# A change to a kernel

A Trainium2 kernel in raw Bass. Each change is traced through the code before it is run; then its result is given, and at the end why.

## The inputs

From the reference program:

~~~python
D_MODEL = 2048
BATCH = 1
SEQ = 256
DEPTH = 1
HEAD_DIM = 128
GRID_W = 64
Q_BLOCK = 128
EPS = 1e-6
A_HEADS = D_MODEL // (2 * HEAD_DIM)
A_KV_HEADS = A_HEADS // 4
A_GROUP = A_HEADS // A_KV_HEADS
A_ROPE_THETA = 10000.0
AXIAL_DIM = HEAD_DIM // 2
B_VDIM = 2 * HEAD_DIM
B_HEADS = D_MODEL // (2 * B_VDIM)
PARTIAL_ROPE_DIM = HEAD_DIM // 4
PARTIAL_ROPE_THETA = 500000.0
A_Q = A_HEADS * HEAD_DIM
A_KV = A_KV_HEADS * HEAD_DIM
B_QK = B_HEADS * 2 * HEAD_DIM
B_V = B_HEADS * B_VDIM
D_IN = A_Q + 2 * A_KV + 2 * B_QK + B_V
D_MIX = A_Q + B_V
D_FF = 5632
DEPTH_2 = 2
CTX_LEN = 256
POOL_WIDTH = D_MODEL // 4
CONV_WIDTH = D_MODEL // 4
NA_WIDTH = D_MODEL - POOL_WIDTH - CONV_WIDTH
MIX_WIDTH = POOL_WIDTH + NA_WIDTH + CONV_WIDTH
POOL_WINDOWS = (2, 4, 8, 16)
POOL_GROUP = POOL_WIDTH // len(POOL_WINDOWS)
NA_HEAD_DIM = 64
NA_HEADS = NA_WIDTH // NA_HEAD_DIM
NA_KH = 8
NA_KW = 16
ROPE_THETA = 10000.0
CONV_K = 31
NORM_EPS = 1e-6
LN_EPS = 1e-5
OFF_A_V = 0
def setup_inputs(seed=0):
    out = dict(first_inputs(seed))
    for name, value in second_inputs(seed + 1).items():
        if name != "x":
            out[name + "_2"] = value
    return out
def setup_inputs(seed=0):
    import zlib
    import numpy as np
    out = dict(_drawn_inputs(seed))
    spreads = {}
    factors = {'ffn1_norm': 5.081,
     'mix_norm': 3.025,
     'a_q_norm': 8.0,
     'a_k_norm': 8.0,
     'b_q_norm': 4.934,
     'b_k_norm': 4.578,
     'b_subln': 5.887,
     'ffn2_norm': 8.0,
     'out_norm': 2.875,
     'ctx_2': 2.794,
     'b_mod_2': 8.0,
     'norm_g_2': 8.0,
     'pool_scale_2': 4.243,
     'na_rpb_2': 24.703,
     'conv_dw_b_2': 57.762,
     'conv_ln_g_2': 42.021,
     'conv_ln_b_2': 64.0,
     'conv_pw_b_2': 60.247,
     'final_norm_g_2': 21.201}
    for name, (base, spread) in spreads.items():
        noise = np.random.default_rng([zlib.crc32(name.encode()), seed]).standard_normal(out[name].shape)
        drawn = base * np.exp(spread * noise) if base else spread * noise
        out[name] = __import__('jax').numpy.asarray(drawn.astype(out[name].dtype))
    for name, factor in factors.items():
        out[name] = (out[name] * factor).astype(out[name].dtype)
    return out
~~~

## The kernel

This version passes the check below. Parts that the changes do not touch are left out, as marked.

~~~python
from contextlib import ExitStack
import numpy as np
import concourse.bass as bass
from concourse import mybir
F32 = mybir.dt.float32
F32R = mybir.dt.float32r
ACT = mybir.ActivationFunctionType
ALU = mybir.AluOpType
AX = mybir.AxisListType.X
P = 128
D = 2048
KT = D // P
L = 256
CH = 512
# ... lines 15 to 23 left out
GRID = 64
NB = 192
# ... lines 26 to 34 left out
KH = D // 2
MODS = 96
def rope_tables():
    t = np.arange(L, dtype=np.float32)
    rows, cols = np.floor(t / GRID).astype(np.float32), (t % GRID).astype(np.float32)
# ... lines 40 to 43 left out
    def pair(dim):
        r, c = table(rows, dim, 10000.0), table(cols, dim, 10000.0)
# ... lines 46 to 63 left out
def bias_rows(rpb):
# ... lines 65 to 71 left out
    b = np.where((k_col >= first) & (k_col < first + 16), b, np.float32(-1e30))
    rows = np.zeros(rpb.shape[:2] + (2, P, NB), np.float32)
    rows[..., 0:P] = b.reshape(rpb.shape[:2] + (2, P, P))
    return np.ascontiguousarray(rows.transpose(0, 3, 1, 2, 4).reshape(rpb.shape[0], P, NA_H, 2 * NB))
# ... lines 76 to 82 stand in the diff
            tg_lo ss_made var_made sd_made const_in rows_in cols_made cols_taken gate_act dve_step
             x_in0 x_in1 x_in2 x_in3 sq_made oh_hi oh_lo rope_in roped qk_ss qk_sd cg_done cg_taken s_done m_ready p_made pn_made
# ... lines 85 to 91 stand in the diff
        top = [base]
        def at(name, offset, shape, dt=F32):
            top[0] = max(top[0], base + offset + 4 * int(np.prod(shape[1:])))
            return nc.alloc_sbuf_tensor_at(name, shape, dt, offset=base + offset)
        K1 = 1024
# ... lines 97 to 100 left out
        Q = 96 * K1
        h1 = [at("h1_hi", H, [P, KT, L], F32R), at("h1_lo", H + 16 * K1, [P, KT, L], F32R)]
        x1 = at("x1", H + 48 * K1, [P, 2, D])
# ... lines 104 to 130 left out
        x4 = at("x4", Q, [P, 4, D])
# ... lines 132 to 141 left out
        pdT = at("pdT", Q + 52 * K1, [P, 4, 2 * L])
        gatb = at("gatb", Q + 48 * K1, [P, 2, D])
        fgain = at("fgain", Q + 64 * K1, [P, D])
        yT = at("yT", Q + 64 * K1, [P, 4, 2, YW])
# ... lines 146 to 152 stand in the diff
        vw1 = at("vw1", Q + 99 * K1, [P, 2 * CH])
        vw2 = [at("vw2a", Q + 103 * K1, [P, CH]), at("vw2b", Q + 81 * K1, [P, CH])]
        pr = at("pr", H + 8 * K1, [P, 4, CH])
# ... lines 156 to 170 left out
        ident = keep("ident", [P, P])
# ... lines 172 to 179 left out
        mG = keep("mG", [P, 2, 2, KT])
# ... lines 181 to 191 left out
        mx = keep("mx", [P, 2, 2])
# ... lines 193 to 199 left out
        ones = keep("ones", [P, P])
# ... lines 201 to 206 left out
        cgw = ctx.enter_context(nc.psum_tensor("cgw", [P, 2, CH], F32))
        cg = [cgw[:, i, :] for i in range(2)]
        phases = {}
        total = [0, 0, 0, 0, 0]
        def phase(name, pieces, taken, groups, fulls=0, turns=None):
            phases[name] = Phase(*total)
            for k, n in enumerate((pieces, taken, groups, fulls, groups if turns is None else turns)):
# ... lines 214 to 232 left out
        for ly in range(2):
# ... lines 234 to 237 left out
            phase(f"mx{ly}", 0, 0, 16, 0, 8)
# ... lines 239 to 250 left out
        def now(table, s):
            return [table.index(s)] if s in table else []
# ... lines 253 to 274 left out
        def wait(eng, name, value):
            if not isinstance(value, int) or value > 0:
                eng.wait_ge(S[name], value)
        def spot(g):
            m, q = divmod(g, 4)
            return 2 * m + q % 2, q // 2
# ... lines 281 to 292 stand in the diff
            return (cg[0], cg[1], tp[0], tp[1])[t] if ly == 0 else tp[t]
        def taps_of(ly, p):
            if p >= 64:
                return (32 + p,) if p < 96 else ()
# ... lines 297 to 331 left out
        def hi_piece(act, g):
# ... lines 333 to 335 left out
            wait(act, "pieces_used", g + 1 - RING)
            act.activation(hi[:, g % RING, :], raw_piece(g), ACT.Copy).then_inc(S["hi_made"], 1)
# ... lines 338 to 348 left out
        def chunk_pieces(pe, src, nt, p0, kts, bank, free, after=None, before=None, apart=False, between=None):
# ... lines 350 to 393 left out
        def bank_done(eng, ph, nt, c, t, kts=16):
# ... lines 395 to 439 left out
        def mod_load(eng, n):
            wait(eng, "mod_done", n - 1)
# ... lines 442 to 447 left out
        def _(sp):
            def unit(g, src):
                wait(sp, "lo_made", 4 * ((g - RING) // 2) + g % 2 + 3 if g >= RING else 0)
# ... lines 451 to 488 left out
            for ly in range(2):
# ... lines 490 to 497 left out
                for k, (c, _) in enumerate(CA):
                    if k == 2:
                        wait(sp, "acc_taken", phases[f"ca{ly}"].taken)
# ... lines 501 to 505 left out
                for nm_, c0, n_, _ in SEGS[ly]:
                    if nm_ == "k":
                        sp.wait_ge(S["tg_lo"], ph.groups)
# ... lines 509 to 514 left out
                sp.dma_start(x4[:, 0:2, :], xs_v).then_inc(S["x4r_in"], 16)
                if ly == 0:
                    sp.dma_start(x4[:, 2:4, :], ctx_v).then_inc(S["x4r_in"], 16)
                load_wide(wout2[ly], phases[f"o2{ly}"], 0, 4, True)
            sp.wait_ge(S["y1_made"], 1)
            sp.dma_start(out_v[:, 1], x4[:, 1]).then_inc(S["y_out"], 16)
        @block.scalar
        def _(act):
            def consts():
                act.dma_start(ident[:], a["ident"]).then_inc(S["const_in"], 16)
# ... lines 525 to 542 left out
            def x_hi(ph, v, c):
                for f in range(2):
                    act.wait_ge(S["tp_done"], ph.groups + 2 * c + f + 1)
# ... lines 546 to 636 left out
            def exps(q):
# ... lines 638 to 642 left out
                rows, sums = p_rows(q)
# ... lines 644 to 659 left out
            def head_square(pos, t, h):
# ... lines 661 to 664 left out
                act.activation(sqj[:, n % 2, n // 2 % 4 * HD:(n // 2 % 4 + 1) * HD], qk_src(pos, t)[:, h * HD:(h + 1) * HD],
                               ACT.Square, accum_out=qss[:, t, col:col + 1]).then_inc(S["hq_made"], 1)
            def at1_side(s):
# ... lines 668 to 682 left out
                for g in now(T_AT, s - 5):
                    act.wait_ge(S["tq_done"], g + 1)
                    c0 = TG[g][2]
                    act.activation(qkT[:, c0:c0 + 2, :], cg[TG[g][3]][:].rearrange("p (k n) -> p k n", n=L),
                                   ACT.Copy).then_inc(S["tq_taken"], 1)
# ... lines 688 to 698 left out
                for h in now((155, 156, 166, 167), s):
                    act.wait_ge(S["tp_done"], g0 + h + 1)
                    act.activation(oT_hi[:, 8 + 2 * h:10 + 2 * h, :], cg[h % 2][:].rearrange("p (k n) -> p k n", n=L),
                                   ACT.Copy).then_inc(S["tg_hi"], 1)
# ... lines 703 to 712 left out
            for i in range(LOOK, 64 + LOOK):
                hi_piece(act, phases["o1"].pieces + i)
                at1_side(9 * 16 + i)
                if i == 35:
                    act.wait_ge(S["hq_made"], 52)
# ... lines 718 to 722 left out
            def second_lap(j):
# ... lines 724 to 733 left out
                if j == 31:
                    act.wait_ge(S["rs_made"], norms[0])
            u_hi = gate_up(phases["g2"], 1, second_lap)
            x_w = [0]
            def w_squares(c, t):
                x_w[0] += 1
                act.wait_ge(S["w_made"], x_w[0])
# ... lines 741 to 765 left out
            def last_product_square(t):
                act.wait_ge(S["w_made"], 7 + t)
# ... lines 768 to 775 left out
            def ca0_side(c, j):
# ... lines 777 to 780 left out
                if j in (5, 7):
                    t = (5, 7).index(j)
                    act.wait_ge(S["rs_made"], 5)
# ... lines 784 to 803 left out
            for ly in range(2):
                nt = NT[ly]
                z_side = (ca0_side, ca1_side)[ly]
                def ca_side(c, j, ly=ly, nt=nt, z_side=z_side):
                    z_side(c, j)
                    ph = phases[f"ca{ly}"]
                    if c in (2, 4) and 5 <= j < 5 + nt:
                        act.wait_ge(S["acc_taken"], ph.taken + c * nt)
                        t = j - 5
                        if c == 2:
                            act.activation(ca[:, 1, t], ca[:, 1, t], ACT.Sigmoid).then_inc(S["sig_made"], 1)
                        else:
                            act.activation(ca[:, 4, t], ca[:, 4, t], ACT.Silu).then_inc(S["ag_made"], 1)
                    if c == 3 and j in (2, 3, 8, 9):
# ... lines 818 to 821 left out
                        act.activation(yT[:, k, 0:nt // 2, PAD:PAD + L].rearrange("p s (r n) -> p s r n", r=4),
                                       tp[k % 2][:, 0:nt * P].rearrange("p (s n r) -> p s r n", r=4, n=GRID),
                                       ACT.Copy).then_inc(S["yt_taken"], 1)
                    if (c, j) in pool_places(ly)[1]:
                        g = pool_places(ly)[1].index((c, j))
                        act.wait_ge(S["pl_done"], 4 * ly + g + 1)
                        act.activation(pdT[:, g, 0:nt * P], cg[g % 2][:, 0:nt * P], ACT.Copy).then_inc(S["pl_taken"], 1)
# ... lines 829 to 831 left out
                def gate_c(c, j, ly=ly, nt=nt):
                    if c == 0 and 5 <= j < 5 + nt:
                        act.wait_ge(S["acc_taken"], phases[f"ca{ly}"].taken + 5 * nt)
                        act.activation(gC[:, j - 5], ca[:, 2, j - 5], ACT.Silu).then_inc(S["gc_made"], 1)
                k0 = 4 if ly else 0
                def turn_columns(c, ly=ly, nt=nt):
                    act.wait_ge(S["conv_step"], 132 * ly + 129 + c)
                    act.activation(by_columns(c, nt).rearrange("p (s n r) -> p s r n", r=4, n=GRID),
                                   cv[:, c, 0:nt * P].rearrange("p (s r n) -> p s r n", r=4, n=GRID),
                                   ACT.Copy).then_inc(S["cv_turned"], 1)
# ... lines 842 to 848 left out
                def gates(c, nt=nt, ly=ly):
# ... lines 850 to 852 left out
                def take_k(p, cgs=cgs):
                    act.wait_ge(S["cg_done"], cgs + 2 * p + 2)
                    act.activation(Tk[p % 2][:], cg[1][:], ACT.Copy).then_inc(S["cg_taken"], 1)
                def g_side(c, j, ly=ly, nt=nt):
# ... lines 857 to 860 left out
                    if p == 15:
                        act.wait_ge(S["z_made"], (5 if ly else 0) + 1)
                        act.activation(sv[:, 0:nt], sv[:, 0:nt], ACT.Sqrt).then_inc(S["cf_sd"], 1)
                    if p == 22:
                        gates(0)
# ... lines 866 to 874 left out
                gates(1)
# ... lines 876 to 887 left out
                def na_pt(u):
                    act.wait_ge(S["pt_done"], u0 + u + 1)
                    act.wait_ge(S["o_done"], 12 + v0 + max(u // 2 - 1, 0))
                    w = NK if kinds[u % U][1] < 2 else 2 * L
                    act.activation(pt[:, u % 4, 0:w], tp[u % 2][:, 0:w], ACT.Copy).then_inc(S["pt_taken"], 1)
# ... lines 893 to 912 left out
                def o_hi(n, ly=ly, nt=nt):
                    ph, dst = phases[f"mx{ly}"], hT[0][:, kt_of(n), 0:nt * P]
                    if n in O_TURNED:
                        k = O_TURNED.index(n)
                        act.wait_ge(S["tp_done"], ph.turns + k + 1)
                        act.activation(dst, o_bank(nt, k), ACT.Copy).then_inc(S["tg_hi"], 1)
                    else:
                        act.wait_ge(S["o_taken"], o_total(ly + 1))
                        act.activation(tok_tiles(dst), head_rows(nt, n), ACT.Copy).then_inc(S["tg_hi"], 1)
# ... lines 922 to 931 stand in the diff
                        if j == 5 + 2 * (t // 2) + t % 2:
                            act.wait_ge(S["acc_taken"], phases[f"o2{ly}"].taken + nt * (c - 1) + t + 1)
                            square(sqj2[:, t % 2], x4[:, t, (c - 1) * CH:c * CH], ssp[:, t, c - 1:c])
# ... lines 935 to 938 left out
                    if c == 3 and j == 14:
                        act.activation(zs[:, 5:6], ones[:, 0:1], ACT.Sqrt)
# ... lines 941 to 943 left out
                def last_sums(ly, nt):
                    for t in range(2):
                        act.wait_ge(S["acc_taken"], phases[f"o2{ly}"].taken + 3 * nt + t + 1)
                        square(sqj2[:, t], x4[:, t, 3 * CH:D], ssp[:, t, 3:4])
# ... lines 948 to 953 left out
            act.wait_ge(S["rs_made"], norms[0])
            act.wait_ge(S["w_made"], x_w[0] + 8)
            act.activation(x4[:, 0], x4[:, 0], ACT.Copy, scale=zs[:, 0:1]).then_inc(S["y_made"], 1)
            act.wait_ge(S["y_made"], 1)
            act.dma_start(out_v[:, 0], x4[:, 0]).then_inc(S["y_out"], 16)
            act.wait_ge(S["y_out"], 32)
        @block.vector
        def _(dve):
# ... lines 962 to 964 left out
            def group_lo(g, dst, dst_hi, src):
                dve.wait_ge(S["tg_hi"], g + 1)
                dve.tensor_tensor(dst, src, dst_hi, ALU.subtract).then_inc(S["tg_lo"], 1)
            def sum_squares(nt):
# ... lines 969 to 972 left out
                dve.tensor_scalar(rs[:, 0:nt], ss[:, 0:nt], 1.0 / D, EPS, ALU.mult, ALU.add).then_inc(S["var_made"], 1)
            def reciprocal_root(nt):
                dve.wait_ge(S["sd_made"], norms[0])
                dve.reciprocal(rs[:, 0:nt], sd[:, 0:nt]).then_inc(S["rs_made"], 1)
            def x_lo(ph, v, c):
                for f in range(2):
                    dve.wait_ge(S["tg_hi"], ph.groups + 2 * c + f + 1)
# ... lines 980 to 984 left out
                    ins.then_inc(S["tg_lo"], 1)
            def modulation(ly, c):
# ... lines 987 to 991 left out
                dve.tensor_tensor(mG[:, ly, c], mod[:, 2 * KT:3 * KT], bmod[:, b0 + 2 * KT:b0 + 3 * KT], ALU.add)
                link(dve.tensor_tensor(mA[:, c], mod[:, KT:2 * KT], bmod[:, b0 + KT:b0 + 2 * KT], ALU.add))
                dve.scalar_tensor_tensor(out=mA[:, c], in0=mA[:, c], scalar=1.0, in1=vec[:, (3 + ly) * KT:(4 + ly) * KT],
                                         op0=ALU.add, op1=ALU.mult).then_inc(S["mods_made"], 1)
# ... lines 996 to 999 left out
            def z_reciprocal(a, b):
                norms[0] += 1
                dve.wait_ge(S["sd_made"], norms[0])
                dve.reciprocal(zs[:, a:b], zs[:, a:b]).then_inc(S["rs_made"], 1)
            def z_diag(a, n, at=0):
                dve.wait_ge(S["rs_made"], norms[0])
                dve.tensor_tensor(sdg[:, at:at + n], ident[:].unsqueeze(1).broadcast_to([P, n, P]),
                                  zs[:, a:a + n].unsqueeze(2).broadcast_to([P, n, P]), ALU.mult).then_inc(S["s_diag"], 1)
            def z_full(ph, src, n, streams):
                f0 = ph.fulls + later(streams)
                wait(dve, "tg_lo", ph.groups - ph.fulls + f0 + n - 1)
                cols = slice(streams[0] * L, (streams[-1] + 1) * L)
                dve.tensor_tensor(tm2[:, n % 2, cols], src[:, kt_of(n), cols], cg[int(streams == (1,))][:, cols], ALU.mult)\
                   .then_inc(S["tg_full"], 1)
            def z_lo(ph, n, streams):
                kt = kt_of(n)
                dve.wait_ge(S["tg_hi"], ph.groups + later(streams) + n + 1)
                for who in streams:
                    cols = slice(who * L, (who + 1) * L)
                    ins = dve.scalar_tensor_tensor(out=hT[1][:, kt, cols], in0=tm2[:, n % 2, cols],
                                                   scalar=mB[:, who, kt:kt + 1], in1=hT[0][:, kt, cols].bitcast(F32),
                                                   op0=ALU.add, op1=ALU.subtract)
                ins.then_inc(S["tg_lo"], 1)
            def mod_part(n):
# ... lines 1024 to 1026 left out
                wait(dve, "mod_done", n)
# ... lines 1028 to 1033 left out
            def gate_up(ph, gates, ly, extra):
# ... lines 1035 to 1038 left out
                for c in range(FC):
# ... lines 1040 to 1047 left out
                    for t in range(2):
                        dve.wait_ge(S["gate_act"], gates + 2 * c + t + 1)
# ... lines 1050 to 1093 left out
            dve.memset(ones[:], 1.0).then_inc(S["cols_taken"], 1)
# ... lines 1095 to 1107 left out
            def first_lap(j):
# ... lines 1109 to 1114 left out
                if j == 30:
                    reciprocal_root(2)
                    dve.wait_ge(S["rs_made"], norms[0])
# ... lines 1118 to 1124 left out
            def i1_side(c, j):
# ... lines 1126 to 1131 left out
                if j == 14:
                    reciprocal_root(2)
                    dve.wait_ge(S["rs_made"], norms[0])
            def proj_take(pos, t):
                if t == 0 and 3 <= pos <= 6:
                    dve.wait_ge(S["tq_done"], (2, 5, 7, 9)[pos - 3])
# ... lines 1138 to 1197 left out
            def normalise(q):
                dve.wait_ge(S["p_made"], q + 1)
                rows, sums = p_rows(q)
# ... lines 1201 to 1313 left out
                dve.tensor_tensor(xv, acc[2 * (c % 2) + t][:], xv, ALU.add).then_inc(S["acc_taken"], 1)
# ... lines 1315 to 1336 left out
                dve.tensor_tensor(v, v, gain, ALU.mult).then_inc(S["w_made"], 1)
            def d2_side(c, j):
# ... lines 1339 to 1347 left out
                if c == 3 and j == 32:
                    z_sums(4, 6, 4)
                    dve.tensor_scalar(zv[:, 4:6], zv[:, 4:6], 1.0 / D, EPS, ALU.mult, ALU.add).then_inc(S["var_made"], 1)
# ... lines 1351 to 1353 left out
                if c == 3 and j == 43:
                    down_take(phases["d2"], 3, 0)
                    dve.wait_ge(S["og_in"], 16 * 4)
                    last_product(0)
            def last_product(t):
                wait(dve, "acc_taken", phases["n40"].taken - 1 + t)
                dve.tensor_tensor(cst[:, t], x1[:, t, 3 * CH:D], ogc[:], ALU.mult).then_inc(S["w_made"], 1)
# ... lines 1361 to 1371 left out
            dve.wait_ge(S["sbc_done"], 2)
# ... lines 1373 to 1387 left out
            def ca1_side(c, j):
# ... lines 1389 to 1396 left out
                if p == 4:
                    bank_done(dve, phases["o20"], 4, 3, 3)
                    dve.tensor_tensor(tm3[:], acc[3][:], gatb[:, 1, 3 * CH:D], ALU.mult).then_inc(S["tmp_made"], 1)
                    dve.wait_ge(S["tmp_made"], 16)
                    xv = x4[:, 3, 3 * CH:D]
                    dve.tensor_tensor(xv, tm3[:], xv, ALU.add).then_inc(S["acc_taken"], 1)
# ... lines 1403 to 1410 left out
                for n in ctx_kts(p + 1):
                    if n == 0:
                        dve.wait_ge(S["sbc_done"], 4)
# ... lines 1414 to 1417 left out
            for ly in range(2):
# ... lines 1419 to 1422 left out
                    dve.tensor_copy(ca[:, CA[i][1], t], acc[first_bank(nt, i) + t][:]).then_inc(S["acc_taken"], 1)
                z_side = (ca0_side, ca1_side)[ly]
                def ca_side(c, j, ly=ly, nt=nt, z_side=z_side):
                    z_side(c, j)
                    if c == 2 and 8 <= j < 8 + nt:
                        t = j - 8
                        dve.wait_ge(S["sig_made"], 4 * ly + t + 1)
# ... lines 1430 to 1434 left out
                    if c == 4 and j in ((9, 10, 14, 15) if ly == 0 else (14, 15)):
# ... lines 1436 to 1439 left out
                        dve.wait_ge(S["ag_made"], 4 * ly + t + 1)
# ... lines 1441 to 1447 left out
                def rope(c, j, ly=ly):
                    p, r = divmod(16 * c + j - LOOK, 4)
                    xv = qkvg[:, 0:2, 0:2, p * P:(p + 1) * P]
                    if r == 0:
                        dve.wait_ge(S["na_in"], 32 * (ly + 1))
                        wait(dve, "st_dve", 8 * ly + p)
# ... lines 1454 to 1463 left out
                    else:
                        dve.wait_ge(S["rot_made"], 3 * (8 * ly + p + 1))
                        dve.tensor_tensor(xv, rot[:, 0], rot[:, 1], ALU.add).then_inc(S["st_dve"], 1)
# ... lines 1467 to 1477 left out
                def conv_gate(t, ly=ly, nt=nt):
                    if t == 0:
                        dve.wait_ge(S["gc_made"], 4 * ly + nt)
# ... lines 1481 to 1497 left out
                def conv_end(c, j, ly=ly, nt=nt):
# ... lines 1499 to 1508 left out
                    if p == 17:
                        dve.wait_ge(S["cf_sd"], ly + 1)
# ... lines 1511 to 1513 left out
                for nm_, c0, n_, snt in SEGS[ly]:
# ... lines 1515 to 1521 left out
                    def take4(i, t, c0=c0, nm_=nm_, snt=snt):
                        bank = acc[first_bank(snt, i + (nm_ == "q")) + t]
                        dve.tensor_copy(qkvg[:, c0 // 2, t, bass.ds(i * CH, CH)], bank[:]).then_inc(S["acc_taken"], 1)
# ... lines 1525 to 1528 left out
                dve.wait_ge(S["acc_taken"], phases[f"mx{ly}"].taken)
                cg0 = 12 + 16 * ly
                G = U // 2
                def na_max(u):
# ... lines 1533 to 1539 left out
                    if t < 2:
                        first = (2 * (2 * (u // U) + e) + t) * NB
                        w = ball[:, first:first + NB]
                        both = bass.AP(tensor=w.tensor, offset=w.offset, ap=[w.ap[0], [2 * NA_H * NB - first, 2], [1, NB]])
# ... lines 1544 to 1552 left out
                def na_gate(g):
# ... lines 1554 to 1558 left out
                    wait(dve, "gr_made", v0 + g - 1)
                    link(dve.reciprocal(rr4[:, s:s + 2, 0:n], sm4[:, s:s + 2, 0:n]))
                    for k in range(n):
                        gv = qkvg[:, 3, t + k, g // G * P:(g // G + 1) * P].rearrange("p (e d) -> p e d", d=NA_D)
                        ins = dve.tensor_tensor(gv, gv, rr4[:, s:s + 2, k:k + 1].broadcast_to([P, 2, NA_D]), ALU.mult)
# ... lines 1564 to 1590 left out
                def o_low(n, ly=ly, nt=nt):
                    dve.wait_ge(S["tg_hi"], phases[f"mx{ly}"].groups + n + 1)
                    high, low = (h[:, kt_of(n), 0:nt * P] for h in hT)
                    if n in O_TURNED:
                        dve.tensor_tensor(low, o_bank(nt, O_TURNED.index(n)), high.bitcast(F32),
                                          ALU.subtract).then_inc(S["tg_lo"], 1)
                    else:
                        dve.tensor_tensor(tok_tiles(low), head_rows(nt, n), tok_tiles(high.bitcast(F32)),
                                          ALU.subtract).then_inc(S["tg_lo"], 1)
                for n in range(LOOK):
                    o_low(n)
                def add_gated(i, t, ly=ly, nt=nt):
                    cols = bass.ds(i * CH, CH)
# ... lines 1604 to 1610 stand in the diff
                    v = (16 if ly else 0) + t + 1 + nt * i
                    dve.wait_ge(S["tmp_made"], v)
                    xv = x4[:, t, cols]
                    dve.tensor_tensor(xv, tm2[:, t % 2], xv, ALU.add).then_inc(S["acc_taken"], 1)
# ... lines 1615 to 1629 stand in the diff
                        if c == 3 and j == 15:
                            for t in range(2):
                                bank_done(dve, phases["o20"], 4, 3, t)
                                add_gated(3, t)
                            z_sums(0, 2, 14)
                            dve.tensor_scalar(zv[:, 0:2], zv[:, 0:2], 1.0 / D, EPS, ALU.mult, ALU.add)\
# ... lines 1636 to 1640 left out
                    elif c and j in (9, 10):
                        dve.wait_ge(S["fin_in"], 16)
# ... lines 1643 to 1650 left out
                dve.wait_ge(S["sbc_done"], 3)
                z_first(phases["n41"], zst2, (0,))
                z_full(phases["n41"], zst2, 2, (0,))
            for t in range(2):
                w_tile(x4, fgain[:, 3 * CH:D], t, 3)
            z_sums(0, 2, 0)
            dve.tensor_scalar(zv[:, 0:2], zv[:, 0:2], 1.0 / D, EPS, ALU.mult, ALU.add).then_inc(S["var_made"], 1)
            z_reciprocal(0, 2)
            dve.wait_ge(S["rs_made"], norms[0])
            dve.wait_ge(S["w_made"], 16)
            dve.tensor_scalar(x4[:, 1], x4[:, 1], zs[:, 1:2], None, ALU.mult).then_inc(S["y1_made"], 1)
        @block.tensor
        def _(pe):
            def fill(bank, n):
                for _ in range(n):
                    pe.matmul(bank[:, 0:2 * P], ones[:], dw[:].rearrange("p a n -> p (a n)"), start=True, stop=True)
            z_turned = [0]
            def z_turn(src, t0, d0):
                for f in range(2):
                    z_turned[0] += 1
                    wait(pe, "zt_taken", z_turned[0] - 2)
                    for k in range(2):
                        for t in range(2):
                            cols = slice(d0 + (2 * f + k) * P, d0 + (2 * f + k + 1) * P)
                            ins = pe.transpose(tp[f][:, k * L + t * P:k * L + (t + 1) * P], src[:, t0 + t, cols], ident[:])
                    ins.then_inc(S["zt_done"], 1)
            def rows_over(n, c0, k, at=0, bank=cg[0]):
                pe.wait_ge(S["s_diag"], n + 1)
                pe.matmul(bank[:, c0:c0 + k * P], ones[:], sdg[:, at:at + k].rearrange("p k n -> p (k n)"), start=True,
                          stop=True).then_inc(S["sbc_done"], 1)
            def begin(ph):
                pe.wait_ge(S["tg_lo"], ph.groups)
                wait(pe, "acc_taken", ph.taken)
            def x_turn(ph, c, ready=None):
                if ready:
                    ready()
                for f in range(2):
                    wait(pe, "tg_lo", ph.groups + 2 * c + f - 1 if c else ph.groups)
                    for k in range(2):
                        for t in range(2):
                            d0 = (4 * c + 2 * f + k) * P
                            ins = pe.transpose(tp[f][:, k * L + t * P:k * L + (t + 1) * P], x1[:, t, d0:d0 + P], ident[:])
                    ins.then_inc(S["tp_done"], 1)
            def h_ready(nph, kt):
                pe.wait_ge(S["tg_lo"], nph.groups + kt // 2 + 1)
            def gate_up(ph, nph, gates, turn):
                def u_turn(c):
                    pe.wait_ge(S["acc_taken"], ph.taken + 2 * c + 2)
                    pe.wait_ge(S["cols_taken"], 7)
                    for f in range(2):
                        pe.wait_ge(S["tg_lo"], ph.groups + 2 * c + f - 1)
                        for k in range(2):
                            for t in range(2):
                                ins = pe.transpose(tp[f][:, k * L + t * P:k * L + (t + 1) * P],
                                                   ub[:, t, (2 * f + k) * P:(2 * f + k + 1) * P], ident[:])
                        ins.then_inc(S["tp_done"], 1)
                for c in range(FC):
                    p0 = ph.pieces + 32 * c
                    for j in range(32):
# ... lines 1710 to 1713 left out
                        for t in range(2):
                            if kt == 0 and c == 0:
                                wait(pe, "acc_taken", ph.taken - 3 + 2 * half + t)
                            elif kt == 0 and half == 0:
                                pe.wait_ge(S["gate_act"], gates + 2 * (c - 1) + t + 1)
# ... lines 1719 to 1739 left out
            def down_proj(ph, gates, u_turn, after, apart=False):
                def last_rows(j):
                    pe.wait_ge(S["tg_lo"], ph.groups - (2 if kt_of(j) < FT - 4 else 0))
# ... lines 1743 to 1746 left out
                for c in range(4):
                    def free(t, c=c):
                        if c == 0:
                            pe.wait_ge(S["gate_act"], gates + 2 * FC)
# ... lines 1751 to 1761 left out
            def stream(ph, src, chunks, nt, before, after=lambda p: None):
                for c in range(chunks):
                    chunk_pieces(pe, src, nt, ph.pieces + 16 * c, 16, acc,
                                 lambda t, c=c: wait(pe, "acc_taken", ph.taken + nt * (c - 1) + t + 1 if c else
                                                     ph.taken + min(t + 1 - before, 0)), lambda j, c=c: after(16 * c + j))
            def stream2(ph, src, chunks, after, ready=None):
                for c in range(chunks):
                    def free(t, c=c):
                        wait(pe, "acc_taken", ph.taken + 2 * (c - 2) + t + 1)
# ... lines 1771 to 1783 left out
            pe.transpose(acc[0][:, 0:NV], vrow[:], ident[0:NV, 0:NV]).then_inc(S["cols_made"], 1)
# ... lines 1785 to 1789 left out
            def rows_turn():
                pe.wait_ge(S["tg_lo"], phases["n1"].groups + 7)
# ... lines 1792 to 1809 left out
            def heads_turn(g):
# ... lines 1811 to 1814 left out
                elif g == 2:
                    pe.wait_ge(S["tq_taken"], 1)
# ... lines 1817 to 1823 left out
                ins.then_inc(S["tq_done"], 1)
            def scores(q):
                if q in (2, 7, 14, 15):
                    pe.wait_ge(S["p_made"], q - 1)
                else:
                    pe.wait_ge(S["tq_taken"], (3, 3, 0, 4, 5, 6, 7, 0, 8, 9, 10, 11, 12, 13)[q])
# ... lines 1830 to 1834 left out
            def turn_p(k, pv):
                pe.wait_ge(S["pn_made"], k + 1)
                if k == 0:
                    pe.wait_ge(S["tg_lo"], g0)
# ... lines 1839 to 1844 left out
            def head_values(q):
                pe.wait_ge(S["cg_taken"], q + 1)
                wait(pe, "oh_lo", q)
# ... lines 1848 to 1863 left out
            def diff_turn(h):
# ... lines 1865 to 1867 left out
                else:
                    pe.wait_ge(S["tg_lo"], g0 + h - 1)
# ... lines 1870 to 1873 left out
                ins.then_inc(S["tp_done"], 1)
# ... lines 1875 to 1924 left out
            def d2_side(c, j):
                if c and j == 15:
                    pe.wait_ge(S["w_made"], 2 * c)
# ... lines 1928 to 1935 left out
            pe.wait_ge(S["w_made"], 8)
# ... lines 1937 to 1946 left out
            def z_stream(ph, nph, nt, after):
                for p in range(32 if nt == 2 else 0):
                    c, j = shared(p)
                    kt = kt_of(j)
                    if c == 0:
                        pe.wait_ge(S["tg_lo"], nph.groups + j + 1)
# ... lines 1953 to 1965 left out
                for c in range(2 if nt == 2 else 0, 5):
# ... lines 1967 to 1970 left out
                    chunk_pieces(pe, hT_tile, nt, ph.pieces + 16 * c, 16, acc[b:b + nt], free, lambda j, c=c: after(c, j),
                                 (lambda j: pe.wait_ge(S["tg_lo"], nph.groups + j + 1)) if c == 0 else None)
            units, cgs = 0, 12
            for ly in range(2):
                nt = NT[ly]
                def ca_side(c, j, ly=ly, nt=nt):
                    if ly:
                        ca1_side(c, j)
                    if (c, j) == (2, 13) or (c, j) == (3, 3):
                        c0 = 0 if c == 2 else 2
                        pe.wait_ge(S["glu_made"], 4 * ly + nt)
                        wait(pe, "zt_taken", z_turned[0])
# ... lines 1983 to 1988 left out
                    if (c, j) in pool_places(ly)[0]:
                        g = pool_places(ly)[0].index((c, j))
                        if g == 0:
                            pe.wait_ge(S["ca_const_in"], 48 * (ly + 1))
                            pe.wait_ge(S["acc_taken"], phases[f"ca{ly}"].taken + 3 * nt)
                            pe.wait_ge(S["tg_lo"], phases[f"ca{ly}"].groups)
# ... lines 1995 to 2012 left out
                pe.wait_ge(S["tg_lo"], phases[f"ca{ly}"].groups)
# ... lines 2014 to 2034 left out
                def staged(p, ly=ly, nt=nt, cgs=cgs):
                    pe.wait_ge(S["st_dve"], 8 * ly + p + 1)
# ... lines 2037 to 2064 left out
                pe.wait_ge(S["acc_taken"], phases[f"mx{ly}"].taken - 2)
# ... lines 2066 to 2086 left out
                def na_turn(u):
                    pe.wait_ge(S["p_made"], 16 + u0 + u + 1)
                    pe.wait_ge(S["pt_taken"], max(u0 + u - 1, 0))
                    for j in range(3 if kinds[u % U][1] < 2 else 4):
                        src = pr[:, u % 4, j * P:(j + 1) * P] if kinds[u % U][1] < 2 else \
                            pr[:, u % 4, (j % 2) * L + j // 2 * P:(j % 2) * L + j // 2 * P + P]
                        ins = pe.transpose(tp[u % 2][:, j * P:(j + 1) * P], src, ident[:])
                    ins.then_inc(S["pt_done"], 1)
                def na_gate(g):
# ... lines 2096 to 2098 left out
                    for k in range(2 if t == 2 else 1):
                        ins = pe.transpose(acc[3][:, c0 + k * P:c0 + (k + 1) * P],
                                           qkvg[:, 3, t + k, g // G * P:(g // G + 1) * P], ident[:])
                    ins.then_inc(S["gt_done"], 1)
                def na_values(g):
                    t, c0 = kinds[2 * g % U][1], g % 2 * L
                    w, local = (P, 1) if t < 2 else (L, 0)
                    pe.wait_ge(S["pt_taken"], u0 + 2 * g + 2)
# ... lines 2107 to 2134 left out
                pe.wait_ge(S["acc_taken"], phases[f"mx{ly}"].taken)
# ... lines 2136 to 2142 left out
                pe.wait_ge(S["pt_taken"], units)
                ring = 8 // nt
                def o_turn(n, ly=ly, nt=nt, ring=ring):
                    ph, kt, k = phases[f"mx{ly}"], kt_of(n), O_TURNED.index(n)
                    if k >= ring:
                        pe.wait_ge(S["tg_lo"], ph.groups + O_TURNED[k - ring] + 1)
                    if k in (2, 3):
                        pe.wait_ge(S["o_taken"], o_total(ly + 1))
                    for t in range(nt):
                        src = ya[:, t, kt * P:(kt + 1) * P] if kt < 4 else gC[:, t, (kt - 12) * P:(kt - 11) * P]
                        ins = pe.transpose(o_bank(nt, k)[:, t * P:(t + 1) * P], src, ident[:])
                    ins.then_inc(S["tp_done"], 1)
                for n in range(ring):
                    o_turn(n)
# ... lines 2157 to 2166 stand in the diff
                        z_turn(x4, t0, (c - 1) * CH)
                ph = phases[f"o2{ly}"]
                for c in range(4):
                    def free(t, c=c, ph=ph, nt=nt, ly=ly):
# ... lines 2171 to 2178 left out
                            pe.wait_ge(S["acc_taken"], phases["ca1"].taken - 2)
                            z_turn(x4, 0, 3 * CH)
                    b = first_bank(nt, c)
                    chunk_pieces(pe, hT_tile, nt, ph.pieces + 16 * c, 16, acc[b:b + nt], free, lambda j, c=c: o2_side(c, j),
# ... lines 2183 to 2189 stand in the diff
        def _(pool):
            def gain_load(c):
                wait(pool, "w_made", 2 * c)
                pool.dma_start(ogc[:], row_bc(a["out_norm"][0:1, c * CH:(c + 1) * CH], CH)).then_inc(S["og_in"], 16)
            def ctx_load(c):
                if c == 0:
                    pool.wait_ge(S["tg_lo"], phases["d2"].groups)
                else:
                    pool.wait_ge(S["zt_taken"], 2 + 4 * (c - 1))
# ... lines 2199 to 2224 left out
            for ly in range(2):
# ... lines 2226 to 2229 left out
                        pool.dma_start(xs_v[:, t], x4[:, t, :]).then_inc(S["xs_out"], 16)
                if ly == 1:
                    pool.wait_ge(S["conv_step"], 132)
# ... lines 2233 to 2238 stand in the diff
                pool.dma_start(cpw[:], a["conv_pw_2"][ly].rearrange("(k p) n -> p k n", p=P)).then_inc(S["cf_in"], 16)
                pool.dma_start(cpb[:], row_bc(a["conv_pw_b_2"][ly:ly + 1, :], CH)).then_inc(S["cf_in"], 16)
                for h in range(2):
# ... lines 2242 to 2247 left out
                    bias_load(h)
                pool.wait_ge(S["yc_made"], (4 if ly else 0) + nt)
                pool.dma_start(vw1[0:96, :], qkvg[32:P, 2, 0, :]).then_inc(S["vw_in"], 16)
# ... lines 2251 to 2256 stand in the diff
                    for c in range(4):
                        pool.wait_ge(S["acc_taken"], phases["o20"].taken + 4 * c + 2)
                        pool.dma_start(xs_v[:, :, c * CH:(c + 1) * CH], x4[:, 0:2, c * CH:(c + 1) * CH])\
                            .then_inc(S["xs_out"], 16)
            pool.wait_ge(S["tg_lo"], phases["o21"].groups)
            pool.dma_start(fgain[:], row_bc(a["final_norm_g_2"], D)).then_inc(S["fin_in"], 16)
def kinds_of(nt):
    return [(e, t) for t in ((0, 1, 2) if nt == 4 else (0, 1)) for e in range(2)]
def kernel(**inputs):
# ... lines 2266 to 2274 left out
    arrays.update(cosa=cosa, sina=sina, cosb=cosb, sinb=sinb, cosn=cosn, sinn=sinn, pmat=pool_matrices(),
                  ident=np.eye(P, dtype=np.float32))
    nc = bacc.Bacc("TRN2", target_bir_lowering=False, num_devices=1)
# ... lines 2278 to 2284 stand in the diff
~~~

## The check

Each version is built for the chip and then run in the instruction-level simulator with its race detector on. The run must end, and the outputs must be finite and agree with the reference within bounds. A version can fail by a data race, a semaphore race, a deadlock, NaN or inf, wrong values, a read of memory that it has not written, or a refusal by the build. The simulator fills memory that was never written with NaN and refuses most reads of bytes that still belong to an earlier tile.

## Change 1, to the kernel above

~~~diff
--- before.py
+++ after.py
@@ -76,7 +76,7 @@
 class Phase:
     def __init__(self, pieces, taken, groups, fulls, turns):
         self.pieces, self.taken, self.groups, self.fulls, self.turns = pieces, taken, groups, fulls, turns
-def build(nc, a, out, xs_dram):
+def build(nc, a, out, xs_dram, gate_rows):
     ctx = ExitStack()
     with ctx:
         sem_names = """raw0 raw1 raw2 raw3 hi_made lo_made pieces_used acc_done acc_taken tp_done tg_full tg_hi
@@ -85,7 +85,7 @@
             o_done o_taken lam_e ob_made x4_in xs_out ctx_in c_raw c_again modg0 modg1 modd0 modd1 mod_done silu_c
             ca_const_in glu_made gates_made yt_done yt_taken pl_done pl_taken py_done py_taken pad_made
             conv_step cf_in cf_done z_made cz_done s_made pw_done yc_made na_in bias_in0 bias_in1 bias_in2 bias_in3 nil_made rot_made
-            st_dve pt_done pt_taken gs_done gs_taken x4r_in fin_in y_out gate_diag rs_made cf_sd zt_done zt_taken w_made og_in s_diag sbc_done mods_made y1_made sig_made ag_made gc_made hq_made tq_done tq_taken
+            st_dve pt_done pt_taken gm_out gat_in0 gat_in1 gat_in2 gat_in3 x4r_in fin_in y_out rs_made cf_sd zt_done zt_taken w_made og_in s_diag sbc_done mods_made y1_made sig_made ag_made gc_made hq_made tq_done tq_taken
             vw_in cv_turned tmp_made y_made gr_made gt_done gt_taken""".split()
         S = {n: ctx.enter_context(nc.semaphore(n)) for n in sem_names}
         base = (nc.sbuf_base + 63) // 64 * 64
@@ -146,7 +146,6 @@
         cv = at("cv", Q + 73 * K1, [P, 4, 2 * L])
         ya = at("ya", Q + 83 * K1, [P, 4, CH])
         gC = at("gC", Q + 91 * K1, [P, 4, CH])
-        dg = at("dg", Q + 83 * K1, [P, 2, CH])
         Tq = [at("Tq0", Q + 64 * K1, [P, CH]), at("Tq1", Q + 68 * K1, [P, CH])]
         Tk = [at("Tk0", Q + 66 * K1, [P, CH]), at("Tk1", Q + 70 * K1, [P, CH])]
         rot = at("rot", Q + 99 * K1, [P, 2, 2, 2, P])
@@ -281,12 +280,6 @@
         def kt_of(n):
             u, half = spot(n)
             return 2 * u + half
-        def gate_at(nt, c, j):
-            at_ = ((0, 8), (0, 9), (1, 3), (1, 4), (1, 7), (1, 8), (2, 3), (2, 4)) if nt == 4 else \
-                ((0, 8), (1, 3), (2, 3), (3, 3))
-            return [at_.index((c, j))] if (c, j) in at_ else []
-        def strip_of(nt, i):
-            return (i % 2, i // 2) if nt == 4 else (0, i)
         def o_bank(nt, k):
             return tp[k % 2][:] if nt == 4 else (tp[0], tp[1], acc[2], acc[3])[k % 4][:, 0:L]
         def side_bank(ly, t):
@@ -922,10 +915,6 @@
                 def o2_side(c, j, ly=ly, nt=nt):
                     if c == 0 and j < 16:
                         o_hi(j)
-                    for i in gate_at(nt, c, j - 6):
-                        who, k = strip_of(nt, i)
-                        act.wait_ge(S["gs_done"], 8 * ly + i + 1)
-                        act.activation(gatb[:, who, k * CH:(k + 1) * CH], cg[i % 2][:], ACT.Copy).then_inc(S["gs_taken"], 1)
                     if c == 0:
                         return
                     for t in range(nt):
@@ -1604,7 +1593,7 @@
                     if t == 0:
                         if i == 0:
                             dve.wait_ge(S["x4r_in"], 32 if ly == 0 else 48)
-                        dve.wait_ge(S["gs_taken"], 8 * ly + nt // 2 * (i + 1))
+                        dve.wait_ge(S[f"gat_in{i}"], 16 * (ly + 1))
                     dve.wait_ge(S["acc_taken"], phases[f"o2{ly}"].taken + t - 1 + nt * i)
                     dve.tensor_tensor(tm2[:, t % 2], acc[first_bank(nt, i) + t][:], gatb[:, t // 2, cols], ALU.mult)\
                        .then_inc(S["tmp_made"], 1)
@@ -1615,15 +1604,6 @@
                 def o2_side(c, j, ly=ly, nt=nt):
                     if c == 0 and j < 16:
                         o_low(j)
-                    for i in gate_at(nt, c, j):
-                        who, k = strip_of(nt, i)
-                        wait(dve, "gs_done", 8 * ly + i - 1)
-                        if i == 0:
-                            dve.wait_ge(S["tp_done"], phases[f"mx{ly}"].turns + 4)
-                        dve.tensor_tensor(dg[:, i % 2].rearrange("p (k n) -> p k n", n=P),
-                                          ident[:].unsqueeze(1).broadcast_to([P, 4, P]),
-                                          mG[:, ly, who, 4 * k:4 * k + 4].unsqueeze(2).broadcast_to([P, 4, P]),
-                                          ALU.mult).then_inc(S["gate_diag"], 1)
                     if ly == 0:
                         if c == 0 and j in (6, 9):
                             modulation(1, (6, 9).index(j))
@@ -2157,10 +2137,6 @@
                 def o2_side(c, j, ly=ly, nt=nt, ring=ring, o_turn=o_turn):
                     if c == 0 and j + ring in O_TURNED:
                         o_turn(j + ring)
-                    for i in gate_at(nt, c, j - 1):
-                        pe.wait_ge(S["gate_diag"], 8 * ly + i + 1)
-                        wait(pe, "gs_taken", 8 * ly + i - 1)
-                        pe.matmul(cg[i % 2][:], ones[:], dg[:, i % 2], start=True, stop=True).then_inc(S["gs_done"], 1)
                     if ly == 0 and c and j in (8, 10):
                         t0 = j - 8
                         pe.wait_ge(S["acc_taken"], phases["o20"].taken + 4 * (c - 1) + t0 + 2)
@@ -2183,7 +2159,6 @@
                                  (lambda j, ly=ly: pe.wait_ge(S["tg_lo"], phases[f"mx{ly}"].groups + j + 1))
                                  if c == 0 else None, c == 3, x_ready if c == 3 else None)
                 if ly == 0:
-                    pe.wait_ge(S["gs_taken"], 8)
                     rows_over(2, 0, 2)
                     fill(cg[1], 4)
         @block.gpsimd
@@ -2233,6 +2208,10 @@
                     pool.wait_ge(S["tg_full"], phases["n41"].fulls + 16 + 6)
                 pool.memset(yT[:, :, :, 0:PAD], 0.0).then_inc(S["pad_made"], 1)
                 pool.memset(yT[:, :, :, PAD + L:YW], 0.0).then_inc(S["pad_made"], 1)
+                pool.wait_ge(S["mods_made"], 2 * ly + 2)
+                pool.wait_ge(S["acc_taken"], phases[f"s{ly}k"].taken)
+                pool.dma_start(gate_rows[ly].rearrange("w (k p) -> p w k", p=P), mG[:, ly],
+                               allow_slow_non_contiguous=True).then_inc(S["gm_out"], 16)
                 pool.wait_ge(S["acc_taken"], phases[f"s{ly}g"].taken)
                 pool.wait_ge(S["st_dve"], 8 * (ly + 1))
                 pool.wait_ge(S["cv_turned"], 4 * (ly + 1))
@@ -2251,6 +2230,12 @@
                 pool.dma_start(vw1[96:P, :], qkvg[0:32, 2, 1, :]).then_inc(S["vw_in"], 16)
                 pool.wait_ge(S["pieces_used"], phases[f"mx{ly}"].pieces)
                 pool.memset(nil, 0.0).then_inc(S["nil_made"], 1)
+                pool.wait_ge(S["gm_out"], 16 * (ly + 1))
+                pool.wait_ge(S["tg_lo"], phases[f"mx{ly}"].groups + 12)
+                for c in range(4):
+                    rows = bass.AP(tensor=gate_rows.tensor, offset=gate_rows[ly, 0, c * CH:(c + 1) * CH].offset,
+                                   ap=[[0, P], [D, nt // 2], [1, CH]])
+                    pool.dma_start(gatb[:, 0:nt // 2, c * CH:(c + 1) * CH], rows).then_inc(S[f"gat_in{c}"], 16)
                 for h in (8, 12):
                     bias_load(h)
                 if ly == 0:
@@ -2278,7 +2263,8 @@
     aps = {k: nc.dram_tensor(k, v.shape, F32, kind="ExternalInput").ap() for k, v in arrays.items()}
     out = nc.dram_tensor("y", (1, L, D), F32, kind="ExternalOutput").ap()
     xs = nc.dram_tensor("x_rest", (L, D), F32, kind="Internal").ap()
-    build(nc, aps, out, xs)
+    gates = nc.dram_tensor("gate_rows", (2, 2, D), F32, kind="Internal").ap()
+    build(nc, aps, out, xs, gates)
     r = run_bass_kernel_spmd(nc, [arrays], core_ids=[0])
     y = r.results[0]["y"]
     return y[:, np.argsort(token_order())]
~~~

### Trace

1. Hunks in order.
 - `build` gains `gate_rows`.
 - Semaphores `gs_done gs_taken gate_diag` go; `gm_out` and `gat_in0..3` come.
 - `dg` (Q+83K, over `ya`) goes.
 - `gate_at` and `strip_of` go.
 - ACT loses its copies `cg[i % 2]` -> `gatb`.
 - DVE `add_gated` waits `gat_in{i}` for `16*(ly+1)` instead of `gs_taken`.
 - DVE loses the `dg` products; PE loses the broadcasts into `cg`.
 - PE loses `wait gs_taken 8` before `rows_over(2, 0, 2)`.
 - Pool gains two waits and a DMA `mG[:, ly]` -> `gate_rows[ly]`.
 - Pool gains, before `for h in (8, 12): bias_load(h)`, waits on `gm_out` and on `tg_lo` at `mx.groups + 12`, then four DMAs into `gatb`.
 - The host side adds DRAM `gate_rows` (2, 2, D).

2. Does the DRAM row hold the same values? The old product put `mG[n, ly, who, 4k+kk]` on the diagonal and the ones matmul spread it to column `k*512 + kk*128 + n`. The new store uses `w (k p) -> p w k`, so address kt*128+p holds `mG[p, ly, w, kt]`. For k=2, kk=1, n=5 both give column 1157 and kt=9. Equal.

3. Store operands: the source is [128, 2, 16], the destination [128, 2, 16] with steps 1, 2048, 128. That is 4096 one-element runs, 256 per engine over 16 engines, and the partition is dim 0 on the SBUF side. Both sides are fp32, DRAM and SBUF, legal for a Pool DMA.

4. Is `mG` written before the store? `modulation(ly, c)` writes `mG[:, ly, c]`, then `mA`, and the last operation increments `mods_made`. Layer 1's two calls stand in o20 at `j in (6, 9)`, giving 4 = 2*1+2; layer 0 needs 2. The increment rides on a later instruction of the same strict FIFO queue, behind a `link`. The layer 0 calls are left out, but the count agrees with two `c` values per layer.

5. `wait_ge(S["acc_taken"], phases["s0k"].taken)`: can it block? The next old Pool waits include `st_dve 8*(ly+1)`, and `rope` works on `qkvg[:, 0:2]`, which needs the k segment to have been taken. The new wait is for the start of that segment, so it is no later than an existing one.

6. Load operands: the source AP is `[[0, 128], [D, nt//2], [1, 512]]`. For ly=0, nt=4 it takes two rows; for ly=1, nt=2 one row. The destination `gatb[:, 0:nt//2, c*512:...]` has the same shape. `gm_out` reaches 16 then 32 and is waited for before the loads, as the Trainium skill's DMA page requires for a DMA that reads what an earlier one wrote.

7. `gat_in` counts: one DMA per c per layer, so 16 and 32. `add_gated(i, 0)` waits 16 or 32. The second load is behind layer 1's `tg_lo`, well after the layer 0 waits. No ambiguous count.

8. Why +12? `kt_of(n)` for n = 0..15 gives 0,2,1,3,4,6,5,7,8,10,9,11,12,14,13,15. `o_turn` sources are kt<4 and kt>=12, so n = 4..11 read `head_rows`. Twelve `o_low` increments put all those reads in the past. `gatb` occupies Q+48K..Q+64K, while `ya` (83K) and `gC` (91K) lie outside. The +12 plainly guards the overwrite, though the neighbouring allocations are left out.

9. Removed PE wait: `rows_over(2, 0, 2)` writes `cg[0]` after `s_diag >= 3`. `z_diag` follows `rs_made`, which follows `sd_made` from ACT late in o20. The older ACT and DVE readers of `cg` are behind that, and the `gs` matmuls themselves are gone. This closes.

10. What stands behind the new `tg_lo` wait on Pool? The queue is now: `pieces_used >= mx.pieces`, memset `nil`, wait `gm_out`, wait `tg_lo >= mx.groups + 12`, four `gatb` loads, then `bias_load(8)` and `bias_load(12)`. A sequencer wait holds every later instruction on that queue. Who needs heads 8..15 of the bias, and when?

11. `na_max(u)` reads `ball` at `(2*(2*(u//U)+e)+t)*NB`. For nt=4, U = len(kinds_of) = 6. u=0 uses heads 0/1; u=24 has u//U=4 and e=0, so head 8; u=47 has u//U=7 and e=1, so head 15. These bytes come from the bias loads: four semaphores `bias_in0..3` match groups starting at 0, 4, 8, 12, and the 8 and 12 groups are loaded by this per-layer Pool loop. The bodies of `bias_load` and the wait inside `na_max` are left out, but heads 8..15 of layer 0 have no other printed load, and a passing kernel must wait for them.

12. Could those loads serve the next layer instead? For ly=1 there would be no user, and layer 0 would lack its second half. The placement just after the `nil` memset, gated by `pieces_used` at the start of mx, also fits current-layer attention.

13. What produces `tg_lo` = mx0.groups+12? Only `o_low(0..11)`. On DVE, `for n in range(LOOK): o_low(n)` follows the attention definitions. `o_low(4)` waits `tg_hi >= mx.groups+5`, which is `o_hi(4)`. That takes the else branch: `act.wait_ge(S["o_taken"], o_total(ly + 1))`, all attention outputs of the layer. PE turns agree: `o_turn` with k=2 waits `o_taken` too, after `pt_taken, units`.

14. Following the chain: `o_taken` at its total needs `na_values` of the last groups, which need `pt_taken` up to the last unit, hence `p_made`, hence the maximum and the bias for units 24..47, hence `bias_in2` and `bias_in3`. Those DMAs sit on Pool behind `tg_lo >= mx0.groups+12`, which needs `o_low(11)`, which needs `o_taken`. The cycle is closed: Pool -> DVE -> ACT -> attention -> Pool. In the old order Pool reached `bias_load(8)` straight after the memset.

15. Does any earlier trouble come first? The store in step 3 and the count in step 4 hold. The `gatb` loads never issue in layer 0, so no overlap of theirs can be met. The stall comes at unit 24 of layer 0 on every schedule.

16. Ranking: the cycle in step 14 is certain and is met before any new read of `gatb`. The remaining doubt is only the unprinted bodies of `bias_load` and `na_max`. The forecast is a hang in layer 0's neighbourhood attention, with Pool held on `tg_lo` and the second half of the biases never loaded.

Verdict before the run: it deadlocks (chance of passing: 4 in 100).

### Result

The version deadlocked.

~~~text
DeadlockException: Deadlock detected!
simulate(): machine quiescent with 38 timeline(s) still parked — deadlock:
  core 0 I-13831: parked on SemWait { wait: SyncWait { sync_type: semaphore, id: 175, ant_name: Some("bias_in2"), wait_mode: sem_ge_imm, wait_value: Some(16), wait_reg: None }, receive_overhead_ns: 7 }
  core 0 I-1763: parked on SemWait { wait: SyncWait { sync_type: semaphore, id: 140, ant_name: Some("o_taken"), wait_mode: sem_ge_imm, wait_value: Some(28), wait_reg: None }, receive_overhead_ns: 0 }
  core 0 I-30459: parked on SemWait { wait: SyncWait { sync_type: semaphore, id: 136, ant_name: Some("m_ready"), wait_mode: sem_ge_imm, wait_value: Some(42), wait_reg: None }, receive_overhead_ns: 29 }
[cut]
~~~

## Trying a fix

Step 14 of the trace found this cycle: `bias_in2` parked below 16 is the load for heads 8 to 11, and `o_taken` parked below 28 holds ACT. The repair issues `bias_load(8)` and `bias_load(12)` before Pool's `tg_lo` wait, keeping that wait for `gatb`.

~~~diff
--- before.py
+++ after.py
@@ -2231,4 +2231,6 @@
                 pool.wait_ge(S["pieces_used"], phases[f"mx{ly}"].pieces)
                 pool.memset(nil, 0.0).then_inc(S["nil_made"], 1)
+                for h in (8, 12):
+                    bias_load(h)
                 pool.wait_ge(S["gm_out"], 16 * (ly + 1))
                 pool.wait_ge(S["tg_lo"], phases[f"mx{ly}"].groups + 12)
@@ -2237,6 +2239,4 @@
                                    ap=[[0, P], [D, nt // 2], [1, CH]])
                     pool.dma_start(gatb[:, 0:nt // 2, c * CH:(c + 1) * CH], rows).then_inc(S[f"gat_in{c}"], 16)
-                for h in (8, 12):
-                    bias_load(h)
                 if ly == 0:
                     for c in range(4):
~~~

The bias loads again follow the `nil` memset directly, so attention can finish and `o_low(11)` can release the four `gatb` loads. They precede the `xs_out` stores, which need `add_gated`, so no new cycle appears. No count changes. The remaining risk is a hidden race: the `gatb` loads run for the first time, and the removed gate waits may have ordered left-out accesses. The twelve `tg_lo` steps should cover the head rows. Chance of passing: 83 in 100.

The patched version passed the check.

The run confirms that the order of the loads was the fault; it was not run on a chip. The patch cures it and keeps the change whole: only the two bias loads move. "`o_taken` parked below 28 holds ACT" is unsupported: the message names no engine, and ACT's `o_hi` calls come after its attention work. That `bias_in2` serves heads 8 to 11 rests on the left-out `bias_load`.

## Why change 1 failed

The deciding rule comes from the code: a wait holds back the later instructions of its queue, and no instruction may queue behind a wait whose count needs that instruction's own result.

Before the change, Pool went from the `nil` memset straight to `bias_load(8)` and `bias_load(12)`, so these loads did not depend on the end of the attention that reads them. By that rule a chip would hang too (not run).

The trace in hindsight. The forecast was right, by the right cause. Steps 10, 13 and 14 decided it.

Two examples in step 11 do not hold. By the printed index unit 0, with e = 0, reads head 0 alone, and head 1 belongs to unit 1. Unit 47 has 47 % 6 = 5, so t = 2, and the printed bias read in `na_max` stands under `if t < 2:`. Units 43 and 45, with e = 1 and t = 0 and 1, show head 15 in use. For the same reason step 14's "units 24..47" covers only those with t < 2. The cycle stands, since unit 24 already needs head 8.

Steps 11 and 12 rested on left-out lines, the body of `bias_load` and the wait in `na_max`; the parked wait for `bias_in2`, and the pass once the loads had moved, bear them out. Step 13 assumed that n=4 is absent from the unprinted `O_TURNED`; the printed `o_turn` supports that, since it takes its sources only from `ya` for kt below 4 and from `gC` at `kt - 12`, and `kt_of(4)` is 4.

Step 8 left the neighbours of `gatb` open, and not all of them are left out: `pdT`, printed at `Q + 52 * K1` and 8 KiB long in each partition, lies inside `gatb`. The patched version keeps that wait and those loads and passes in the simulator, which settles nothing about a chip.

To carry over. When a wait is added to an engine's queue, list every instruction queued after it and check whether the count waited for needs one of them, directly or through other engines.
